# A change to a kernel

A Trainium2 kernel in raw Bass. Each change is traced through the code before it is run; then its result is given, and at the end why.

## The inputs

From the reference program:

~~~python
D_MODEL = 1024
BATCH = 1
SEQ = 1024
DEPTH = 1
DEC_BATCH = 1
DEC_SEQ = 32
PAST_LEN = 128
CHUNK = 64
D_MIX = D_MODEL
W_A = D_MIX // 2
W_B = D_MIX - W_A
LRU_BLOCKS = 8
LRU_BW = W_A // LRU_BLOCKS
CONV_W = 4
LRU_C = 8.0
H_B = 4
DK = W_B // H_B
DV = W_B // H_B
N_ADA = 6
PEER_HEADS = 8
N_KEYS = 128
N_EXPERTS = N_KEYS * N_KEYS
D_QUERY = 256
PEER_TOPK = 16
PEER_BLOCK = 128
EPS = 1e-6
OFF_XA = 0
OFF_GA = OFF_XA + W_A
OFF_Q = OFF_GA + W_A
OFF_K = OFF_Q + W_B
OFF_V = OFF_K + W_B
OFF_O = OFF_V + W_B
OFF_I = OFF_O + W_B
OFF_F = OFF_I + H_B
N_IN = OFF_F + H_B
kernel_name = 'hybrid_rglru_mlstm_peer_stream'
~~~

The reference program's inputs, by name, type and shape:

~~~text
x_prompt: float32 [1, 1024, 1024]
x_sample: float32 [1, 32, 1024]
c_prompt: float32 [1, 1024]
c_sample: float32 [1, 1024]
state_lru_h: float32 [1, 1, 512]
state_lru_conv: float32 [1, 1, 3, 512]
state_mlstm_C: float32 [1, 1, 4, 128, 128]
state_mlstm_n: float32 [1, 1, 4, 128]
state_mlstm_m: float32 [1, 1, 4]
norm1_w: float32 [1, 1024]
ada_w: float32 [1, 1024, 6144]
ada_b: float32 [1, 6144]
w_in: float32 [1, 1024, 3080]
b_in: float32 [1, 3080]
conv_w: float32 [1, 4, 512]
conv_b: float32 [1, 512]
lru_wr: float32 [1, 8, 64, 64]
lru_br: float32 [1, 512]
lru_wi: float32 [1, 8, 64, 64]
lru_bi: float32 [1, 512]
lru_lambda: float32 [1, 512]
mlstm_norm_w: float32 [1, 512]
w_out: float32 [1, 1024, 1024]
norm2_w: float32 [1, 1024]
peer_wq: float32 [1, 1024, 2048]
peer_k1: float32 [1, 128, 128]
peer_k2: float32 [1, 128, 128]
peer_u: float32 [1, 16384, 1024]
peer_v: float32 [1, 16384, 1024]
final_norm_w: float32 [1024]
~~~

## The kernel

This version passes the check below. Parts that the changes do not touch are left out, as marked.

~~~python
from contextlib import ExitStack
import concourse.bass as bass
from concourse import mybir
F32 = mybir.dt.float32
BF16 = mybir.dt.bfloat16
I32 = mybir.dt.int32
U32 = mybir.dt.uint32
ALU = mybir.AluOpType
ACT = mybir.ActivationFunctionType
AXX = mybir.AxisListType.X
P = 128
D = 1024
KD = D // P
SEQ, DEC = 1024, 32
T = SEQ + DEC
NT = SEQ // P + 1
# ... lines 17 to 19 left out
PAD = CONV_W - 1
LRU_C = 8.0
H_B = 4
DK = P
N_IN = 2 * W_A + 4 * W_B + 2 * H_B
HEADS, TOPK = 8, 16
GROUPS = P // DEC
S_STEPS = HEADS // GROUPS
TILE_SLOTS = HEADS * TOPK
RING = 8
N_SLOTS = (NT - 1) * TILE_SLOTS + S_STEPS * TOPK
DQ = 256
# ... lines 32 to 37 stand in the diff
NEG = -1.0e30
NEG_MAX = -3.0e38
S_AT = 5
K_ROUTE, K_GATE, K_W, K_FIN = 13, 2, 3, 3
# ... lines 42 to 44 left out
OUTS = [(1, SEQ, D), (1, DEC, D), (1, 1, W_A), (1, 1, PAD, W_A), (1, 1, H_B, DK, DK), (1, 1, H_B, DK),
        (1, 1, H_B), (1, 1, W_A), (1, 1, PAD, W_A), (1, 1, H_B, DK, DK), (1, 1, H_B, DK), (1, 1, H_B)]
def rows(t):
    return P if t < NT - 1 else DEC
# ... lines 49 to 51 left out
def build(nc, A, outs):
    with ExitStack() as ctx:
# ... lines 54 to 57 left out
        mod_dram = nc.dram_tensor("mod_dram", (2, 6 * D), F32, kind="Internal").ap()
        top_dram = nc.dram_tensor("top_dram", (H_B, T), F32, kind="Internal").ap()
        x1_dram = nc.dram_tensor("x1_dram", (T, D), F32, kind="Internal").ap()
        r_hT = sb("r_hT", [P, KD * T])
        r_qk = sb("r_qk", [P, NT * D])
        r_vo = sb("r_vo", [P, NT * (4 * 129 + 512)])
        r_yT = sb("r_yT", [P, KD * T])
        r_w = sb("r_w", [P, 12288])
        r_wq = sb("r_wq", [P, 4 * 516])
        ident = sb("ident", [P, P])
        ones = sb("ones", [P, P])
# ... lines 69 to 77 left out
        r_qs = sb("r_qs", [P, HEADS * DEC])
        hT = r_hT[:, :].rearrange("p (k t) -> p k t", k=KD)
        xin = r_vo[:, 0:NT * D].rearrange("p (t d) -> p t d", t=NT)
        ada = [a.rearrange("p (k n) -> p k n", k=KD) for a in (
            r_w[:, 0:4096], r_w[:, 4096:8192], r_w[:, 8192:12288], r_qk[:, 4096:8192])]
        ada_half = [r_w[:, 8192 + i * 2048:10240 + i * 2048].rearrange("p (k n) -> p k n", k=4) for i in range(2)]
# ... lines 84 to 91 stand in the diff
        yT = r_yT[:, :].rearrange("p (k t) -> p k t", k=KD)
        lru = [r_vo[:, i * XL:(i + 1) * XL] for i in range(8)] + [r_yT[:, 4 * T + i * XL:4 * T + (i + 1) * XL] for i in range(3)]
        xpad, ga, uu = lru[0:2], lru[2:4], lru[4:6]
        rr, ii, aa, dd, pp = lru[6], lru[7], lru[8], lru[9], lru[10]
        wv = r_w[:, 4096:8192].rearrange("p (k n) -> p k n", k=KD)
        wo = r_w[:, 8192:12288].rearrange("p (k n) -> p k n", k=KD)
        vext = r_vo[:, 0:NT * 516].rearrange("p (t h e) -> p t h e", t=NT, h=H_B)
        og = r_vo[:, NT * 516:NT * 1028].rearrange("p (t n) -> p t n", t=NT)
        ra = [r_yT[0:8, (4 + i) * T:(5 + i) * T] for i in range(4)]
        zif, fro, aro, mro = ra[0], ra[1][0:H_B], ra[2][0:H_B], ra[3][0:H_B]
        top_b = r_yT[:, 4 * T:8 * T].rearrange("p (h t) -> p h t", h=H_B)
        wst, nmr, wkr = (r_w[0:H_B, i * T:(i + 1) * T] for i in range(3))
# ... lines 104 to 106 left out
        yTB = [r_hT[:, a:a + 512].rearrange("p (h t) -> p h t", h=H_B) for a in (7360, 2592)]
        kwj = r_hT[:, 512:640]
        g1p, sh2b, a2b = hT[:, 3:5, 484:996], hT[:, 5:7, 484:996], r_wr[:, :]
        cst = r_wq[:, :].rearrange("p (b h e) -> p b h e", b=4, h=H_B)
        wout = r_w[:, 4096:12288].rearrange("p (c k n) -> p c k n", c=2, k=KD)
        xr = r_w[:, 0:3072].rearrange("p (s d) -> p s d", s=3)
        g1s = r_w[:, 3072:4096].rearrange("p (c n) -> p c n", c=2)
        h2 = r_qk[:, :].rearrange("p (t d) -> p t d", t=NT)
        wq_half = [r[:, 0:8192].rearrange("p (h k n) -> p h k n", h=4, k=KD) for r in (r_vo, r_hT)]
# ... lines 116 to 118 left out
        h2T = r_wq[:, 0:2 * D].rearrange("p (b k c) -> p b k c", b=2, k=KD)
# ... lines 120 to 139 left out
        g2b, fwb = r_wr[:, :], r_vo[:, 8192:8192 + D]
        h2Ts = r_hT[:, 8192:8192 + KD * DEC].rearrange("p (k c) -> p k c", k=KD)
        qs = [r_yT[:, 4096:4096 + HEADS * DEC], r_qs[:, :]]
        g2s = h2[0:DEC, 0, :]
        fdump = udump[0]
        at = [0]
        def col(n):
            at[0] += n
            return prm[:, at[0] - n:at[0]]
# ... lines 149 to 151 left out
        bif = col(1)
# ... lines 153 to 157 left out
        wif = col(64).rearrange("p (k n) -> p k n", k=KD)
# ... lines 159 to 173 left out
        wcr = col(NT)
        wcd = col(36).rearrange("p (c h) -> p c h", c=NT)
        wcb = col(36).rearrange("p (c h) -> p c h", c=NT)
# ... lines 177 to 183 stand in the diff
        nc8 = lt2
        assert at[0] <= 552, at[0]
        ra2 = sb("colsx", [P, NT * 16])
        colT = ra2[:, :].rearrange("p (t a h) -> p t a h", t=NT, a=4)
        nwb = r_wq[:, 3 * 516:3 * 516 + W_B]
        bvo = r_wr[:, :].rearrange("p (n w) -> p n w", n=2)
        ps = ctx.enter_context(nc.psum_tensor("ps", [P, 8, 512], F32))
# ... lines 191 to 194 left out
        half_ld, half_done, late_ld = ([sem(f"{n}{i}") for i in range(2)] for n in ("half_ld", "half_done", "late_ld"))
        ada_mm, mod_ev = sem("ada_mm"), sem("mod_ev")
        mod_st = [sem(f"mod_st{i}") for i in range(2)]
# ... lines 198 to 201 left out
        vo_ld, wout_ld = [sem("v_ld"), sem("o_ld")], [sem(f"wout_ld{c}") for c in range(2)]
        n2_ld = [sem(f"n2_ld{i}") for i in range(2)]
        z_mm, z_ev, lg_mm, lg_ev = (sem(n) for n in ("z_mm", "z_ev", "lg_mm", "lg_ev"))
# ... lines 205 to 213 left out
        h_rt, y_ready, y_tr, y_ev = sem("h_rt"), sem("y_ready"), sem("y_tr"), sem("y_ev")
        top_done, top_st, top_ld, d_cut, og_t = (sem(n) for n in ("top_done", "top_st", "top_ld", "d_cut", "og_t"))
        bc_ld, bcp_ld, o_ev = sem("bc_ld"), sem("bcp_ld"), sem("o_ev")
        xr_ld = [sem(f"xr_ld{i}") for i in range(3)]
        x1_st = [sem(f"x1_st{i}") for i in range(3)]
        o_mm, x1_ready, x1_sq, x1_rt, h2_ready, h2_tr, h2_ev = (sem(n) for n in (
            "o_mm", "x1_ready", "x1_sq", "x1_rt", "h2_ready", "h2_tr", "h2_ev"))
# ... lines 221 to 244 left out
            def link(self, ins):
                self.mark(ins)
                self.need()
# ... lines 248 to 257 left out
        def each_tile(eng, tile):
# ... lines 259 to 262 left out
            tile(NT - 2, 1, P, DEC)
            tile(NT - 1, 0, DEC, None)
# ... lines 265 to 268 left out
        x_rows = [A["x_prompt"][0, t * P:(t + 1) * P, :] for t in range(NT - 1)] + [A["x_sample"][0]]
# ... lines 270 to 276 left out
        VO = 51
        units = [(i, n) for i in range(NT - 2) for n in range(2)] + [(i, n) for n in range(2) for i in (NT - 2, NT - 1)]
        vo_bank = [(3, 6, 7, 2)[j % 4] for j in range(14)] + [7, 6, 7, 6]
        def evicted(i, n):
            return VO + units.index((i, n)) + 1
# ... lines 282 to 286 left out
        def _(sp):
            sp.dma_start(prm[:, 0:N_PRM], A["params"]).then_inc(ld_prm, 16)
            bias_rows = A["ada_b"][0].rearrange("(b n) -> b n", b=12)
            for b in range(4):
                sp.dma_start(ada[b], A["ada_w"][b].rearrange("p (k n) -> p k n", k=KD)).then_inc(ada_ld[b], 16)
# ... lines 292 to 294 left out
                if b == 0:
                    sp.dma_start(abias, bias_rows[0:4].partition_broadcast(2)).then_inc(ld_ab, 16)
            def load_z(i):
                if i < 8:
                    sp.wait_ge(ada_mm, 1 + i // 4)
                else:
# ... lines 301 to 306 stand in the diff
                    if b == 4:
                        sp.wait_ge(ada_mm, 3)
                    else:
                        sp.wait_ge(half_done[i], b - 4)
# ... lines 311 to 321 stand in the diff
            load_z(8)
            load_z(9)
            load_ada(5)
# ... lines 325 to 335 left out
            for n, dst in ((1, wo), (0, wv)):
# ... lines 337 to 339 left out
                else:
                    sp.wait_ge(z_mm, 48)
                sp.dma_start(dst, A["w_vo"][n].rearrange("p (k n) -> p k n", k=KD)).then_inc(vo_ld[n], 16)
            for c in range(2):
                sp.wait_ge(z_mm, VO + 16 + 2 * c)
                sp.dma_start(wout[:, c], A["w_out"][c].rearrange("p (k n) -> p k n", k=KD)).then_inc(wout_ld[c], 16)
            def load_wq(h):
                sp.dma_start(wqs[h], A["peer_wq"][h].rearrange("p (k n) -> p k n", k=KD)).then_inc(wq_ld[h], 16)
# ... lines 348 to 360 left out
            sp.wait_ge(o_mm, 2 * NT)
# ... lines 362 to 364 left out
            sp.dma_start(g2b, mod_dram[0, 5 * D:6 * D].partition_broadcast(P)).then_inc(g2_ld, 16)
            sp.dma_start(fwb, A["final_norm_w"].partition_broadcast(P)).then_inc(g2_ld, 16)
            for s in range(3):
                sp.wait_ge(x1_st[s], 48)
            x1_t = x1_dram[0:SEQ].rearrange("(t p) d -> t p d", p=P)
            y_t = outs[0][0].rearrange("(t p) d -> t p d", p=P)
            def finish(t, r, src, dst):
                sp.dma_start(x1s[0:r], src).then_inc(x1_ld, 16)
                sp.wait_ge(y_out, t + 1)
                sp.dma_start(dst, h2[0:r, t, :]).then_inc(y_st, 16)
# ... lines 375 to 378 left out
            sp.dma_start(g2s, mod_dram[1, 5 * D:6 * D].partition_broadcast(DEC)).then_inc(g2_ld, 16)
            finish(NT - 2, P, x1_t[NT - 2], y_t[NT - 2])
            finish(NT - 1, DEC, x1_dram[SEQ:T], outs[1][0])
            sp.wait_ge(y_st, 16 * NT)
        @block.gpsimd
        def _(pool):
            ch = Chain(pool, pool_step)
            for m, v in ((ident[:, :], 0.0), (seleye[:, :, :], 0.0), (ones[:, :], 1.0), (ssq, 1.0), (ssqh, 1.0), (ssq2, 1.0)):
# ... lines 387 to 392 left out
                           allow_small_or_imprecise_dtypes=True).then_inc(consts, 1)
            pool.dma_start(kTt[:, :, :], A["peer_kT"]).then_inc(kt_ld, 16)
            pool.dma_start(r_wr[:, :], A["lru_wri"]).then_inc(ld_wri, 16)
# ... lines 396 to 404 stand in the diff
            pool.dma_start(fro, zif[H_B:2 * H_B, :]).then_inc(f_ld, 16)
            pool.dma_start(cst[:, 2, :, 0:DK], A["state_mlstm_C"][0, 0].rearrange("h k v -> k h v")).then_inc(st_ld, 16)
            pool.dma_start(cst[:, 2, :, DK:DK + 1], A["state_mlstm_n"][0, 0].rearrange("h (k j) -> k h j", j=1),
                           allow_slow_non_contiguous=True).then_inc(st_ld, 16)
            def store(dst, src):
                n_out[0] += 16
                pool.dma_start(dst, src, allow_slow_non_contiguous=True).then_inc(out_st, 16)
# ... lines 412 to 421 left out
            def mod_rows(dst, c, s, n, done):
                src = mod_dram[s, c * D:(c + 1) * D].partition_broadcast(n)
                pool.dma_start(dst[0:n], src if dst is a2b else src.rearrange("p (c n) -> p c n", c=2)).then_inc(done, 16)
            def store_state(s, b):
                store(outs[4 + 5 * s][0, 0].rearrange("h k v -> k h v"), cst[:, b, :, 0:DK])
                store(outs[5 + 5 * s][0, 0].rearrange("h (k j) -> k h j", j=1), cst[:, b, :, DK:DK + 1])
# ... lines 428 to 433 left out
            pool.dma_start(top_b, top_dram[:, :].partition_broadcast(P)).then_inc(top_ld, 16)
# ... lines 435 to 440 left out
            cut_future(1)
            pool.wait_ge(c_upd, 1)
            store_state(1, 1)
# ... lines 444 to 450 stand in the diff
            cut_future(3)
            store_x1(0)
            cut_future(4)
            pool.wait_ge(h2_ready, 1)
            mod_rows(a2b, 4, 0, P, bcp_ld)
            mod_rows(sh2b, 3, 0, P, bcp_ld)
# ... lines 457 to 464 left out
            pool.wait_ge(o_mm, 2 * NT)
            table = A["peer_uv"]
# ... lines 467 to 486 left out
        def _(pe):
            def ada_block(b):
                pe.wait_ge(ada_ld[b], 16)
                if b >= 2:
                    pe.wait_ge(mod_ev, b - 1)
                out = ps[0:2, b % 2, :]
                for k in range(KD):
                    m = nc.tensor.matmul(out, csil[:, :, k], ada[b][:, k, :], start=k == 0, stop=k == KD - 1)
                m.then_inc(ada_mm, 1)
# ... lines 496 to 503 stand in the diff
            for b in range(4):
                ada_block(b)
            pe.wait_ge(mod_ev, 4)
# ... lines 507 to 521 left out
            unit = [0]
            def z_bank():
                u = unit[0]
                unit[0] += 1
                if u >= 4:
                    pe.wait_ge(z_ev, u - 3)
                return u % 4
            gunit = [0]
            nblk = 0
            for b in lb:
                if b[0] == "G":
# ... lines 533 to 536 left out
                    for w in (wrd, wid):
                        for g in range(3):
                            if gunit[0] >= 3:
                                pe.wait_ge(lg_ev, gunit[0] - 2)
# ... lines 541 to 547 left out
                for g, (c0, n) in enumerate(ZG):
# ... lines 549 to 553 left out
                    bank = z_bank()
                    for k in range(KD):
                        m = nc.tensor.matmul(ps[:, bank, 0:n], wblk[:, nblk % 8, k, :], hT[:, k, c0:c0 + n],
                                             start=k == 0, stop=k == KD - 1)
                    m.then_inc(z_mm, 1)
                nblk += 1
# ... lines 560 to 571 stand in the diff
                pe.wait_ge(lg_ev, 24)
                for t in range(NT):
                    r = rows(t)
                    for a, row in enumerate((wst, nmr, wkr, aro)):
                        nc.tensor.transpose(ps[0:r, 4, (t * 4 + a) * 4:(t * 4 + a) * 4 + 4], row[:, t * P:t * P + r],
                                            ident[0:H_B, 0:H_B])
                nc.tensor.matmul(ps[:, 4, 160:196], ones[0:H_B, :], wcd[0:H_B], start=True, stop=True).then_inc(row_tr, 1)
            def value_gate(j):
                i, n = units[j]
# ... lines 581 to 588 stand in the diff
                    pe.wait_ge(lg_ev, 24)
# ... lines 590 to 596 stand in the diff
                m.then_inc(z_mm, 1)
# ... lines 598 to 604 stand in the diff
                r = rows(t)
                if i >= 1:
                    pe.wait_ge(p_ready, i)
# ... lines 608 to 610 left out
            def products(i):
# ... lines 612 to 621 left out
                for h in range(H_B):
                    dst = ps[:, 5, h * 129:h * 129 + 129] if h < 3 else ps[:, 4, 258:387]
                    m = nc.tensor.matmul(dst, kw[0:r, h, :], vext[0:r, t, h, :], start=True, stop=True)
                m.then_inc(c_mm, 1)
            def heads(i):
# ... lines 627 to 631 left out
                else:
                    pe.wait_ge(z_ev, VO + 14)
                pe.wait_ge(p_ready, i + 1)
                for h in range(H_B):
                    dst = ps[0:r, 2, h * 129:h * 129 + 129] if h < 3 else ps[0:r, 3, 0:129]
                    m = nc.tensor.matmul(dst, prob[i % 2][0:r, h, 0:r], vext[0:r, t, h, :], start=True, stop=True)
# ... lines 638 to 641 left out
                src = t % 2 if t < NT - 1 else 2
                for h in range(H_B):
                    dst = ps[0:r, 3, 129 + h * 129:258 + h * 129] if h < 2 else ps[0:r, 4, (h - 2) * 129:(h - 1) * 129]
                    m = nc.tensor.matmul(dst, qk[:, t, 0, h, 0:r], cst[:, src, h, :], start=True, stop=True)
                m.then_inc(i_mm, 1)
            def turn_y(i):
# ... lines 648 to 650 left out
                if i >= 1:
                    pe.wait_ge(y_ev, i)
                for j in range(4):
                    m = nc.tensor.transpose(ps[:, 1, j * P:j * P + r], og[0:r, t, j * P:(j + 1) * P], ident[0:r, 0:r])
                m.then_inc(y_tr, 1)
            def project(i, c):
# ... lines 657 to 668 stand in the diff
                                         start=k == 0, stop=k == KD - 1)
                m.then_inc(o_mm, 1)
            turn_keys(0)
            products(0)
# ... lines 673 to 681 stand in the diff
                if i >= 2:
                    project(i - 2, 1)
                else:
                    value_gate(15 + 2 * i)
# ... lines 686 to 688 left out
            def turn(t, j, r):
# ... lines 690 to 692 left out
                for k in range(4):
                    m = nc.tensor.transpose(ps[:, 7, k * P:k * P + r],
                                            h2[0:r, t, (4 * j + k) * P:(4 * j + k + 1) * P], ident[0:r, 0:r])
                m.then_inc(h2_tr, 1)
            def turn_sample():
                pe.wait_ge(h2_ev, 2)
                pe.wait_ge(h2_ready, 1)
                for k in range(KD):
                    m = nc.tensor.transpose(ps[:, 7, k * DEC:(k + 1) * DEC], h2[0:DEC, NT - 1, k * P:(k + 1) * P],
                                            ident[0:DEC, 0:DEC])
                m.then_inc(s_tr, 1)
            def query(t, h, p):
# ... lines 705 to 713 left out
                if h == S_AT:
                    if t == 0:
                        pe.wait_ge(s_ev, 1)
                    for c in range(2):
                        for k in range(KD):
                            mm = nc.tensor.matmul(ps[:, 4, 2 * P + c * DEC:2 * P + (c + 1) * DEC],
# ... lines 720 to 744 left out
            pe.wait_ge(o_ev, 2 * (NT - 3) + 2)
# ... lines 746 to 752 left out
            pe.wait_ge(o_ev, 2 * (NT - 2) + 1)
# ... lines 754 to 759 left out
            pe.wait_ge(o_ev, 2 * NT)
# ... lines 761 to 776 left out
        def _(act):
# ... lines 778 to 802 left out
            unit = 0
            def evac_z(b):
                nonlocal unit
                kind, j, cb = blk(b)
                if kind == "xa":
                    dst, off = xpad[j % 2], PAD
                    if j >= 2:
                        act.wait_ge(conv_done, j - 1)
                elif kind == "ga":
                    dst, off = ga[j % 2], 0
                    if j >= 2:
                        act.wait_ge(lru_y, 2 * (j - 1))
                else:
                    dst = qk[:, :, 0 if kind == "q" else 1, j, :]
                scale, bias = (DK ** -0.5, binq[:, j:j + 1]) if kind == "q" else (1.0, binT[:, cb:cb + 1])
                for c0, n in ZG:
                    act.wait_ge(z_mm, unit + 1)
                    full = min(n, SEQ - c0)
                    z, zs = ps[:, unit % 4, 0:full], ps[:, unit % 4, full:n]
                    if kind in ("xa", "ga"):
                        prompt, sample = dst[:, off + c0:off + c0 + full], dst[:, off + SEQ + PAD:off + PAD + T]
                    else:
                        z = z.rearrange("p (t n) -> p t n", n=P)
                        prompt, sample = dst[:, c0 // P:(c0 + full) // P, :], dst[:, NT - 1, 0:DEC]
                    m = nc.scalar.activation(prompt, z, ACT.Identity, scale=scale, bias=bias)
                    if full < n:
                        m = nc.scalar.activation(sample, zs, ACT.Identity, scale=scale, bias=bias)
                    m.then_inc(z_ev, 1)
                    unit += 1
            def gates(f):
                if f:
                    act.wait_ge(lru_scan, f)
                for w, (dst, bias) in enumerate(((rr, hbr), (ii, hbi))):
                    for g in range(3):
                        v = f * 6 + w * 3 + g
                        act.wait_ge(lg_mm, v + 1)
                        nc.scalar.activation(dst[:, g * LG:(g + 1) * LG], ps[:, 4 + v % 3, 0:LG], ACT.Tanh, scale=0.5,
                                             bias=bias[:, f:f + 1]).then_inc(lg_ev, 1)
            def decays(f):
                act.wait_ge(lg_ev, 6 * f + 3)
                if f:
                    act.wait_ge(lru_scan, f)
                nc.scalar.activation(aa[:, 0:UL], rr[:, 0:UL], ACT.Exp, scale=nc4[:, f:f + 1], bias=nc4[:, f:f + 1])
                ch.link(nc.scalar.activation(dd[:, 0:UL], rr[:, 0:UL], ACT.Exp, scale=nc8[:, f:f + 1], bias=nc8[:, f:f + 1]))
                nc.scalar.activation(rr[:, 0:UL], rr[:, 0:UL], ACT.Tanh, scale=c4[:, f:f + 1],
                                     bias=c4[:, f:f + 1]).then_inc(lru_ac, 1)
# ... lines 849 to 855 left out
            for b in lb:
                if b[0] != "G":
                    evac_z(b)
# ... lines 859 to 869 stand in the diff
                act.wait_ge(z_ev, evicted(i, 1))
                nc.scalar.activation(og[0:r, t, :], og[0:r, t, :], ACT.Tanh, scale=0.5).then_inc(og_t, 1)
            act.wait_ge(f_abs, 1)
# ... lines 873 to 880 left out
            def decay_exp(i):
# ... lines 882 to 888 left out
                for h in range(H_B):
                    m = nc.scalar.activation(decay[0:r, h, 0:r], top_b[0:r, h, t * P:t * P + r], ACT.Exp, scale=-1.0,
                                             bias=colT[0:r, t, 3, h:h + 1])
# ... lines 892 to 907 left out
            def head_roots(i):
                r = rows(ORDER[i])
                act.wait_ge(h_sq, 4 * i + 4)
                nc.scalar.activation(ssqh[0:r, 4 * i:4 * i + 4], ssqh[0:r, 4 * i:4 * i + 4], ACT.Sqrt, scale=1.0 / DK,
                                     bias=epsc[0:r]).then_inc(h_rt, 1)
            def turned_y(i):
                r = rows(ORDER[i])
                act.wait_ge(y_tr, i + 1)
                if i >= 2:
                    act.wait_ge(o_mm, 2 * i - 2)
                nc.scalar.activation(yTB[i % 2][:, :, 0:r], ps[:, 1, :].rearrange("p (j t) -> p j t", j=4)[:, :, 0:r],
                                     ACT.Copy).then_inc(y_ev, 1)
            def x1_norm(i):
# ... lines 921 to 923 left out
                nc.scalar.activation(h2[0:r, t, :], xr[0:r, i % 3, :], ACT.Square, accum_out=ssq2[0:r, i:i + 1]).then_inc(x1_sq, 1)
            def x1_root(i):
                r = rows(ORDER[i])
                act.wait_ge(x1_sq, i + 1)
                nc.scalar.activation(ssq2[0:r, i:i + 1], ssq2[0:r, i:i + 1], ACT.Sqrt, scale=1.0 / D,
                                     bias=epsc[0:r]).then_inc(x1_rt, 1)
# ... lines 930 to 980 left out
            def norm(m):
                act.wait_ge(r_mm, m + 2)
                act.wait_ge(r_cp, m + 1)
                nc.scalar.activation(qrt, ps[:, 6, 0:1], ACT.Sqrt, scale=1.0 / DQ, bias=epsc).then_inc(q_rt, 1)
            def softmax(m):
                act.wait_ge(p_in, m + 1)
                nc.scalar.activation(pexp, sv, ACT.Exp, scale=qrs, bias=nsv0, accum_out=psm).then_inc(p_exp, 1)
            wch = Chain(act, w_step)
            def weight(t, h, r, j):
# ... lines 990 to 997 left out
                wch.link(nc.scalar.activation(wc[:, i:i + 1], th[:, i:i + 1], ACT.Identity, scale=gd[:, i:i + 1],
                                              bias=gd[:, i:i + 1]))
# ... lines 1000 to 1040 left out
        def _(dve):
# ... lines 1042 to 1046 left out
            link(V.tensor_scalar(ce, ce, 1.0, None, ALU.add))
            link(V.reciprocal(ce, ce))
            V.tensor_tensor(csil, cT, ce, ALU.mult).then_inc(c_silu, 1)
            def mod_row(b):
                dve.wait_ge(ada_mm, b + 1)
                V.tensor_tensor(modrow[:, b % 4, :], ps[0:2, b % 2, :], abias[:, b, :], ALU.add).then_inc(mod_ev, 1)
# ... lines 1053 to 1056 left out
            V.tensor_scalar(ssq, ssq, 1.0 / D, EPS, ALU.mult, ALU.add).then_inc(x_sq, 1)
# ... lines 1058 to 1065 left out
            for s in range(2):
                m = V.scalar_tensor_tensor(mul1[:, s, :], modT[:, 1, :, s], 1.0, n1T, ALU.add, ALU.mult)
# ... lines 1068 to 1072 left out
            def evict_x(t):
                r, s = rows(t), stream(t)
                dve.wait_ge(x_tr, 2 * t + 1)
                for k in range(4):
                    m = V.tensor_scalar(hT[:, k, t * P:t * P + r], ps[:, 4 + 2 * (t % 2), k * P:k * P + r], mul1[:, s, k:k + 1],
                                        modT[:, 0, k, s:s + 1], ALU.mult, ALU.add)
# ... lines 1079 to 1093 stand in the diff
                    i = k // 4
                    if k % 4 == 0:
                        dve.wait_ge(half_ld[i], 16 * (b - 3))
                    for s in range(2):
                        w, c = ada_half[i][:, k % 4, :], csil[:, s, k:k + 1]
                        if k == 0:
                            m = V.tensor_scalar(acc[s], w, c, None, ALU.mult)
                        else:
                            m = V.scalar_tensor_tensor(acc[s], w, c, acc[s], ALU.mult, ALU.add)
# ... lines 1103 to 1107 left out
                    else:
                        m.then_inc(half_done[i], 1)
                        dve.wait_ge(half_done[i], b - 3)
# ... lines 1111 to 1119 stand in the diff
                link(V.tensor_scalar(w, y, 2.0, None, ALU.add))
                link(V.reciprocal(w, w))
                link(V.tensor_tensor(y, y, w, ALU.mult))
                link(V.tensor_tensor(w, y, y, ALU.mult))
                link(V.tensor_scalar(p, w, LOG1P[-1], None, ALU.mult))
                for c in reversed(LOG1P[:-1]):
                    link(V.scalar_tensor_tensor(p, p, c, w, ALU.add, ALU.mult))
                link(V.scalar_tensor_tensor(p, p, 1.0, y, ALU.add, ALU.mult))
# ... lines 1128 to 1131 left out
            link(V.tensor_tensor(c4, c4, lt1, ALU.add))
# ... lines 1133 to 1140 left out
            for i in range(2):
                link(V.memset(xpad[i][:, 0:PAD], 0.0))
                link(V.memset(ga[i][:, SEQ:SEQ + PAD], 0.0))
            V.tensor_scalar(binq, binT[:, 8:12], DK ** -0.5, None, ALU.mult).then_inc(c8_ready, 1)
            def conv(f):
                x, u = xpad[f % 2], uu[f % 2][:, 0:UL]
                link(V.tensor_copy(x[:, PAD + SEQ:2 * PAD + SEQ], cv0[:, f, :]))
                dve.wait_ge(z_ev, 3 * (zblocks.index(f"xa{f}") + 1))
                link(V.tensor_scalar(u, x[:, 0:UL], convw[:, 0, f:f + 1], convb[:, f:f + 1], ALU.mult, ALU.add))
                for k in range(1, CONV_W):
                    link(V.scalar_tensor_tensor(u, x[:, k:k + UL], convw[:, k, f:f + 1], u, ALU.mult, ALU.add))
                link(V.tensor_copy(cvn[:, 0, f, :], x[:, SEQ:SEQ + PAD]))
                V.tensor_copy(cvn[:, 1, f, :], x[:, UL:XL]).then_inc(conv_done, 1)
            def gate_values(f):
                i, u = ii[:, 0:UL], uu[f % 2][:, 0:UL]
                dve.wait_ge(lg_ev, 6 * f + 6)
                link(V.scalar_tensor_tensor(i, i, 1.0, u, ALU.add, ALU.mult))
            def inner(f):
                th, d, p, g = rr[:, 0:UL], dd[:, 0:UL], pp[:, 0:UL], ga[f % 2][:, 0:UL]
                dve.wait_ge(z_ev, 3 * (zblocks.index(f"ga{f}") + 1))
                link(V.tensor_tensor(p, g, g, ALU.mult))
                link(V.tensor_scalar(p, p, GELU_C, 1.0, ALU.mult, ALU.add))
                link(V.tensor_tensor(p, p, g, ALU.mult))
                dve.wait_ge(lru_ac, f + 1)
                V.scalar_tensor_tensor(d, d, 1.0, th, ALU.add, ALU.mult).then_inc(lru_d3, 1)
            def outer(f):
                i, a, d, p, u, g = ii[:, 0:UL], aa[:, 0:UL], dd[:, 0:UL], pp[:, 0:UL], uu[f % 2][:, 0:UL], ga[f % 2][:, 0:UL]
                s0 = SEQ + PAD
                dve.wait_ge(lru_d4a, 2 * f + 1)
                link(V.scalar_tensor_tensor(p, p, 1.0, g, ALU.add, ALU.mult))
# ... lines 1171 to 1173 left out
                link(V.tensor_tensor_scan(u[:, 0:SEQ], a[:, 0:SEQ], i[:, 0:SEQ], 0.0, ALU.mult, ALU.add))
                V.tensor_tensor_scan(u[:, s0:UL], a[:, s0:UL], i[:, s0:UL], h0T[:, f:f + 1], ALU.mult, ALU.add).then_inc(lru_scan, 1)
                dve.wait_ge(lru_scan, f + 1)
                link(V.tensor_copy(hl[:, 0, f:f + 1], u[:, SEQ - 1:SEQ]))
                link(V.tensor_copy(hl[:, 1, f:f + 1], u[:, UL - 1:UL]))
                V.scalar_tensor_tensor(yT[:, f, 0:SEQ], u[:, 0:SEQ], 0.5, p[:, 0:SEQ], ALU.mult, ALU.mult).then_inc(lru_y, 1)
                V.scalar_tensor_tensor(yT[:, f, SEQ:T], u[:, s0:UL], 0.5, p[:, s0:UL], ALU.mult, ALU.mult).then_inc(lru_y, 1)
# ... lines 1181 to 1194 left out
                    ada_part(6 + 2 * f)
            def evict_unit(j):
                i, n = units[j]
# ... lines 1198 to 1203 stand in the diff
                V.tensor_tensor(vext[0:r, t, :, 0:DK] if n == 0 else og[0:r, t, :], z, b, ALU.add).then_inc(z_ev, 1)
                if n == 0:
                    link(V.memset(vext[0:r, t, :, DK:DK + 1], 1.0))
# ... lines 1207 to 1209 left out
            def gate_out(i):
# ... lines 1211 to 1213 left out
                link(V.scalar_tensor_tensor(og[0:r, t, :], og[0:r, t, :], 1.0, nwb[0:r, :], ALU.add, ALU.mult))
            dve.wait_ge(f_ld, 16)
            dve.wait_ge(z_mm, 48)
# ... lines 1217 to 1221 left out
            dve.wait_ge(z_ev, 51)
            evict_vo(0)
            for t in range(NT):
                c = slice(t * P, t * P + rows(t))
                link(V.tensor_tensor_scan(wst[:, c], ones[0:H_B, 0:rows(t)], fro[:, c], 0.0, ALU.mult, ALU.add))
            link(V.tensor_tensor(aro, zif[0:H_B, :], wst, ALU.subtract))
            link(V.memset(mprev[0:H_B, 0:1], 0.0))
            evict_vo(1)
            for t in range(NT):
                c, e = slice(t * P, t * P + rows(t)), t * P + rows(t)
                link(V.tensor_tensor_scan(mro[:, c], aro[:, c], aro[:, c], mprev[0:H_B, t:t + 1], ALU.max, ALU.max))
                nxt = mprev[0:H_B, t + 1:t + 2] if t < NT - 2 else mend[0:H_B, stream(t):stream(t) + 1]
                link(V.tensor_tensor(nxt, wst[:, e - 1:e], mro[:, e - 1:e], ALU.add))
# ... lines 1235 to 1242 left out
            for t in range(NT):
                c = slice(t * P, t * P + rows(t))
# ... lines 1245 to 1260 left out
            V.tensor_copy(colT[0:DEC, NT - 1], ps[0:DEC, 4, 16 * (NT - 1):16 * NT].rearrange("p (a h) -> p a h", a=4)).then_inc(col_ready, 1)
# ... lines 1262 to 1280 left out
            def carry(i):
                t = ORDER[i]
                src, dst = (t % 2, (t + 1) % 2) if t < NT - 1 else (2, 1)
# ... lines 1284 to 1290 left out
                for h in range(H_B):
                    add = ps[:, 5, h * 129:h * 129 + 129] if h < 3 else ps[:, 4, 258:387]
                    m = V.scalar_tensor_tensor(cst[:, dst, h, :], cst[:, src, h, :], wcb[:, t, h:h + 1], add, ALU.mult, ALU.add)
# ... lines 1294 to 1298 left out
            def mixed_heads(i):
# ... lines 1300 to 1304 left out
                for h in range(H_B):
                    old = ps[0:r, 3, 129 + h * 129:258 + h * 129] if h < 2 else ps[0:r, 4, (h - 2) * 129:(h - 1) * 129]
                    m = V.scalar_tensor_tensor(n[0:r, h, :], old, colT[0:r, t, 0, h:h + 1], n[0:r, h, :], ALU.mult, ALU.add)
# ... lines 1308 to 1312 left out
                link(V.scalar_tensor_tensor(den[0:r], n[0:r, :, DK], -1.0, n[0:r, :, DK], ALU.mult, ALU.max))
                link(V.tensor_tensor(den[0:r], den[0:r], colT[0:r, t, 1, :], ALU.max))
                link(V.reciprocal(rden[0:r], den[0:r]))
                V.tensor_tensor(hh[0:r], n[0:r, :, 0:DK],
                                rden[0:r].unsqueeze(2).broadcast_to([r, H_B, DK]), ALU.mult).then_inc(h_ready, 1)
                dve.wait_ge(h_ready, i + 1)
            def gated(i):
# ... lines 1320 to 1323 left out
                for h in range(H_B):
                    m = V.scalar_tensor_tensor(og[0:r, t, h * P:(h + 1) * P], hh[0:r, h, :],
                                               rsth[0:r, 4 * i + h:4 * i + h + 1], og[0:r, t, h * P:(h + 1) * P], ALU.mult, ALU.mult)
                m.then_inc(y_ready, 1)
            def projected(i, c):
                t = ORDER[i]
                r = rows(t)
                g1 = g1s if t == NT - 1 else g1p
# ... lines 1332 to 1337 stand in the diff
                t = ORDER[i]
                r = rows(t)
                dve.wait_ge(o_ev, 2 * i + 2)
                dve.wait_ge(xr_ld[i % 3], 16 * (i // 3 + 1))
                V.tensor_tensor(xr[0:r, i % 3, :], xr[0:r, i % 3, :], h2[0:r, t, :], ALU.add).then_inc(x1_ready, 1)
            def scaled(i):
# ... lines 1344 to 1349 left out
                link(V.scalar_tensor_tensor(h2[0:r, t, :], xr[0:r, i % 3, :], rstd2[0:r, i:i + 1], a2b[0:r], ALU.mult, ALU.mult))
                b = h2[0:r, t, :].rearrange("p (c n) -> p c n", c=2)
                V.tensor_tensor(b, b, sh2b[0:r], ALU.add).then_inc(h2_ready, 1)
            keys(0)
            weights(0)
            for i in range(NT):
                if i + 1 < NT:
                    keys(i + 1)
# ... lines 1358 to 1366 stand in the diff
                if i >= 1:
                    gated(i - 1)
# ... lines 1369 to 1374 stand in the diff
                    evict_unit(15 + 2 * i)
                if i < 3:
                    gate_out(3 + 2 * i)
# ... lines 1378 to 1386 left out
            s2 = [slice(c * P, (c + 1) * P) for c in range(2)]
            half = [slice(c * TOPK, (c + 1) * TOPK) for c in range(2)]
            lo = [slice(c * TOPK, c * TOPK + 8) for c in range(2)]
            hi = [slice(c * TOPK + 8, c * TOPK + 16) for c in range(2)]
# ... lines 1391 to 1410 left out
            def next_places():
# ... lines 1412 to 1415 left out
                rc.mark(V.tensor_tensor(cand.rearrange("p (a b) -> p a b", a=TOPK),
                                        top[:, 0:TOPK].unsqueeze(2).broadcast_to([P, TOPK, TOPK]),
                                        top[:, TOPK:2 * TOPK].unsqueeze(1).broadcast_to([P, TOPK, TOPK]), ALU.add))
# ... lines 1419 to 1456 left out
            def experts(h):
# ... lines 1458 to 1462 left out
                V.scalar_tensor_tensor(gidx_t[:, h, :], e12[:, half[0]], float(P), e12[:, half[1]],
                                       ALU.mult, ALU.add).then_inc(idx_ready, 1)
# ... lines 1465 to 1490 left out
            def final_square(t, r):
# ... lines 1492 to 1494 left out
                V.tensor_scalar(frs[0:r], fss[0:r], 1.0 / D, EPS, ALU.mult, ALU.add).then_inc(f_var, 1)
# ... lines 1496 to 1589 left out
            final_sum(NT - 1, 0, DEC)
            final_square(NT - 1, DEC)
            final_scale(NT - 1, DEC)
def kernel(**inputs):
    import numpy as _np
# ... lines 1595 to 1597 left out
    arrays, A = {}, {}
    laid = dict(inputs)
    u, v = laid.pop("peer_u"), laid.pop("peer_v")
    laid["peer_uv"] = _np.concatenate([_np.asarray(u)[0], _np.asarray(v)[0]], axis=1)
    col = lambda a, n: _np.asarray(a).reshape(n, P).T
    win = _np.asarray(laid.pop("w_in"))[0].reshape(KD, P, N_IN)
    params = _np.zeros((P, N_PRM), _np.float32)
    parts = [col(laid.pop("c_prompt")[0], KD), col(laid.pop("c_sample")[0], KD), col(laid.pop("norm1_w")[0], KD),
             col(laid["b_in"][0, 0:2048], 16), _np.zeros((P, 1), _np.float32),
             _np.concatenate([col(w, FT) for w in _np.asarray(laid.pop("conv_w"))[0]], axis=1)]
    parts += [col(laid.pop(nm)[0], FT) for nm in ("conv_b", "lru_br", "lru_bi", "lru_lambda")]
    parts += [col(laid.pop("state_lru_h")[0, 0], FT),
# ... lines 1610 to 1616 stand in the diff
    for i, nm in enumerate(("lru_wr", "lru_wi")):
        w = _np.asarray(laid.pop(nm))[0].reshape(FT, 2, 64, 64)
        for half in range(2):
            wri[i, half, :, :, half, :] = w[:, half].transpose(1, 0, 2)
    laid["lru_wri"] = wri.transpose(1, 2, 0, 3, 4, 5).reshape(P, 2 * FT * P)
    laid["ada_w"] = _np.asarray(laid["ada_w"])[0].reshape(KD, P, 12, 512).transpose(2, 1, 0, 3).reshape(12, P, KD * 512)
    laid["w_lin"] = win[:, :, 0:2048].reshape(KD, P, 16, P).transpose(2, 1, 0, 3).reshape(16, P, D)
    laid["w_vo"] = win[:, :, 2048:3072].reshape(KD, P, 2, 512).transpose(2, 1, 0, 3).reshape(2, P, KD * 512)
    laid["w_out"] = _np.asarray(laid["w_out"])[0].reshape(KD, P, 2, 512).transpose(2, 1, 0, 3).reshape(2, P, KD * 512)
    laid["peer_wq"] = _np.asarray(laid["peer_wq"])[0].reshape(KD, P, HEADS, DQ).transpose(2, 1, 0, 3).reshape(HEADS, P, KD * DQ)
    laid["peer_kT"] = _np.stack([_np.asarray(laid.pop(nm))[0].T for nm in ("peer_k1", "peer_k2")], axis=1)
    for name, a in laid.items():
        a = _np.ascontiguousarray(a)
        arrays[f"in_{name}"] = a
        A[name] = nc.dram_tensor(f"in_{name}", a.shape, mybir.dt.from_np(a.dtype), kind="ExternalInput").ap()
    outs = [nc.dram_tensor(f"out_{i}", s, F32, kind="ExternalOutput").ap() for i, s in enumerate(OUTS)]
    build(nc, A, outs)
    r = _run(nc, [arrays], core_ids=[0])
    return tuple(r.results[0][f"out_{i}"] for i in range(len(OUTS)))
~~~

## The check

Each version is built for the chip and then run in the instruction-level simulator with its race detector on. The run must end, and the outputs must be finite and agree with the reference within bounds. A version can fail by a data race, a semaphore race, a deadlock, NaN or inf, wrong values, a read of memory that it has not written, or a refusal by the build. The simulator fills memory that was never written with NaN and refuses most reads of bytes that still belong to an earlier tile.

## Change 1, to the kernel above

~~~diff
--- before.py
+++ after.py
@@ -32,6 +32,7 @@
 EPS = 1e-6
 N_PRM = 162
 ZG = [(0, 384), (384, 384), (768, 288)]
+QT = T // 4
 XL = PAD + SEQ + PAD + DEC
 UL = XL - PAD
 LG = UL // 3
@@ -84,8 +85,7 @@
         abias = r_yT[0:2, 2048:4096].rearrange("p (b n) -> p b n", b=4)
         modrow = r_yT[0:2, 0:2048].rearrange("p (b n) -> p b n", b=4)
         acc = [r_yT[:, 7424 + s * 512:7936 + s * 512] for s in range(2)]
-        late_bias = [r_wq[0:2, i * 512:(i + 1) * 512] for i in range(2)]
-        late_row = [r_wq[0:2, 1024:1536], r_vo[0:2, 8704:9216]]
+        late_bias, late_row = ([r_wq[:, a + i * 256:a + (i + 1) * 256] for i in range(2)] for a in (0, 512))
         sq_junk = r_qk[:, 0:1024]
         wblk = r_w[:, 0:8192].rearrange("p (s k n) -> p s k n", s=8, k=KD)
         qk = r_qk[:, :].rearrange("p (t a h n) -> p t a h n", t=NT, a=2, h=H_B)
@@ -177,7 +177,6 @@
         den = col(4)
         rden = col(4)
         epsc = col(1)
-        pick2 = col(4)
         sel32 = col(DEC)
         ssq2 = col(NT)
         rstd2 = col(NT)
@@ -301,6 +300,9 @@
                     sp.wait_ge(z_mm, 3 * (i - 7))
                 sp.dma_start(wblk[:, i % 8], A["w_lin"][blk(zblocks[i])[2]].rearrange("p (k n) -> p k n", k=KD))\
                     .then_inc(w_ld[i % 8], 16)
+            def spread(dst, src, done):
+                for q in range(2):
+                    sp.dma_start(dst[64 * q:64 * q + 64], src[256 * q:256 * q + 256].partition_broadcast(64)).then_inc(done, 16)
             def load_ada(b):
                 w = A["ada_w"][b].rearrange("p (k n) -> p k n", k=KD)
                 for i in range(2):
@@ -311,11 +313,10 @@
                     sp.dma_start(ada_half[i], w[:, 4 * i:4 * i + 4, :]).then_inc(half_ld[i], 16)
                 if b >= 6:
                     sp.wait_ge(mod_ev, b - 1)
-                sp.dma_start(late_bias[b % 2], bias_rows[b].partition_broadcast(2)).then_inc(late_ld[b % 2], 16)
+                spread(late_bias[b % 2], bias_rows[b], late_ld[b % 2])
                 if b in (8, 9):
-                    sp.wait_ge(mod_st[b % 2], 32)
-                    sp.dma_start(late_row[b % 2], A["norm2_w"][0, (b - 8) * 512:(b - 7) * 512].partition_broadcast(2))\
-                        .then_inc(n2_ld[b % 2], 16)
+                    sp.wait_ge(mod_st[b % 2], 64)
+                    spread(late_row[b % 2], A["norm2_w"][0, (b - 8) * 512:(b - 7) * 512], n2_ld[b % 2])
             for i in range(8):
                 load_z(i)
             load_ada(4)
@@ -396,9 +397,11 @@
             pool.dma_start(nwb[:, :], A["mlstm_norm_w"][0].partition_broadcast(P)).then_inc(ld_nw, 16)
             for b in range(4, 12):
                 pool.wait_ge(mod_ev, b + 1)
-                pool.dma_start(mod_dram[:, b * 512:(b + 1) * 512], late_row[b % 2]).then_inc(mod_st[b % 2], 16)
+                for q in range(2):
+                    pool.dma_start(mod_dram[:, b * 512 + q * 256:b * 512 + (q + 1) * 256],
+                                   late_row[b % 2][64 * q:64 * q + 64:32, :]).then_inc(mod_st[b % 2], 16)
             for s in range(2):
-                pool.wait_ge(mod_st[s], 64)
+                pool.wait_ge(mod_st[s], 128)
             pool.wait_ge(lg_mm, 24)
             pool.dma_start(r_wr[:, :], A["b_in"][0, 2048:2048 + 2 * W_B].partition_broadcast(P)).then_inc(ld_wri, 16)
             pool.wait_ge(z_ev, 51)
@@ -444,7 +447,7 @@
             assert n_out[0] == SAMPLE_STORES, n_out[0]
             cut_future(2)
             pool.wait_ge(z_ev, VO + 2 * NT)
-            mod_rows(g1s, 2, 1, DEC, bc_ld)
+            mod_rows(g1s, 2, 1, P, bc_ld)
             mod_rows(g1p, 2, 0, P, bc_ld)
             mod_rows(a2b, 4, 1, DEC, bc_ld)
             mod_rows(sh2b, 3, 1, DEC, bc_ld)
@@ -496,8 +499,9 @@
             def ada_sum(b):
                 pe.wait_ge(half_done[1], b - 3)
                 pe.wait_ge(mod_ev, b)
-                for s in range(2):
-                    m = nc.tensor.matmul(ps[0:2, 7, :], pick2[:, 2 * s:2 * s + 2], acc[s], start=s == 0, stop=s == 1)
+                for j in range(4):
+                    m = nc.tensor.matmul(ps[32 * j:32 * j + 32, 7, 0:256], ones[:, 0:32],
+                                         acc[j % 2][:, 256 * (j // 2):256 * (j // 2) + 256], start=True, stop=True)
                 m.then_inc(ada_mm, 1)
             pe.wait_ge(consts, 1)
             pe.wait_ge(c_silu, 1)
@@ -560,12 +564,12 @@
                 if b in sums:
                     ada_sum(sums[b])
             pe.wait_ge(ld_prm, 16)
-            for c0, n in ZG:
-                bank = z_bank()
-                for k in range(KD):
-                    m = nc.tensor.matmul(ps[0:8, bank, 0:n], wif[:, k, :], hT[:, k, c0:c0 + n],
+            bank = z_bank()
+            for k in range(KD):
+                for j in range(4):
+                    m = nc.tensor.matmul(ps[32 * j:32 * j + 8, bank, 0:QT], wif[:, k, :], hT[:, k, j * QT:(j + 1) * QT],
                                          start=k == 0, stop=k == KD - 1)
-                m.then_inc(z_mm, 1)
+            m.then_inc(z_mm, 3)
             ROWS_AT = 11
             def turn_rows():
                 pe.wait_ge(row_exp, 1)
@@ -581,8 +585,10 @@
                 t, bank = ORDER[i], vo_bank[j]
                 r, w = rows(t), (wv, wo)[n]
                 prior = [p for p in range(j) if vo_bank[p] == bank]
+                if bank == 6 and j == 5:
+                    pe.wait_ge(lg_ev, 24)
                 if prior:
-                    pe.wait_ge(z_ev, VO + prior[-1] + 1)
+                    pe.wait_ge(z_ev, VO + max(prior[-1] + 1, 2))
                 elif bank == 7:
                     pe.wait_ge(mod_ev, 12)
                 elif bank == 6:
@@ -590,7 +596,15 @@
                 else:
                     pe.wait_ge(z_ev, 48 if bank == 3 else VO)
                 if i == 0:
-                    pe.wait_ge(vo_ld[n], 16)
+                    pe.wait_ge(vo_ld[0], 16)
+                    pe.wait_ge(vo_ld[1], 16)
+                    for k in range(KD):
+                        for j in range(4):
+                            m = nc.tensor.matmul(ps[32 * j:32 * j + 32, bank, 0:256], hT[:, k, SEQ:T],
+                                                 (wv, wo)[j // 2][:, k, 256 * (j % 2):256 * (j % 2) + 256],
+                                                 start=k == 0, stop=k == KD - 1)
+                    m.then_inc(z_mm, 2)
+                    return
                 for k in range(KD):
                     m = nc.tensor.matmul(ps[0:r, bank, :], hT[:, k, t * P:t * P + r], w[:, k, :],
                                          start=k == 0, stop=k == KD - 1)
@@ -598,7 +612,8 @@
             for j in range(14):
                 if j == ROWS_AT:
                     turn_rows()
-                value_gate(j)
+                if j != 1:
+                    value_gate(j)
             pe.wait_ge(col_ready, 2)
             def turn_keys(i):
                 t = ORDER[i]
@@ -657,12 +672,22 @@
                 t = ORDER[i]
                 r = rows(t)
                 if i == 0:
-                    pe.wait_ge(wout_ld[c], 16)
+                    pe.wait_ge(wout_ld[0], 16)
+                    pe.wait_ge(wout_ld[1], 16)
                     pe.wait_ge(z_ev, VO + 2 * NT)
+                    pe.wait_ge(y_ev, 1)
+                    for k in range(KD):
+                        y = yT[:, k, SEQ:T] if k < 4 else yTB[0][:, k - 4, 0:DEC]
+                        for j in range(4):
+                            m = nc.tensor.matmul(ps[32 * j:32 * j + 32, 6, 0:256], y,
+                                                 wout[:, j // 2, k, 256 * (j % 2):256 * (j % 2) + 256],
+                                                 start=k == 0, stop=k == KD - 1)
+                    m.then_inc(o_mm, 2)
+                    return
                 pe.wait_ge(y_ev, i + 1)
                 bank = project_bank(i, c)
                 if bank >= 6 and i >= 1:
-                    pe.wait_ge(o_ev, 2 * i - 1 + c)
+                    pe.wait_ge(o_ev, max(2 * i - 1 + c, 2))
                 for k in range(KD):
                     y = yT[:, k, t * P:t * P + r] if k < 4 else yTB[i % 2][:, k - 4, 0:r]
                     m = nc.tensor.matmul(ps[0:r, bank, :], y, wout[:, c, k, :],
@@ -673,9 +698,9 @@
             for i in range(NT):
                 if i + 1 < NT:
                     turn_keys(i + 1)
-                if i >= 2:
+                if i >= 3:
                     project(i - 2, 0)
-                else:
+                elif i < 2:
                     value_gate(14 + 2 * i)
                 if i + 1 < NT:
                     products(i + 1)
@@ -859,11 +884,11 @@
                 for fn, f in after.get(b, []):
                     fn(f)
             act.wait_ge(lru_y, 2 * FT)
-            for c0, n in ZG:
-                act.wait_ge(z_mm, unit + 1)
-                nc.scalar.activation(zif[:, c0:c0 + n], ps[0:8, unit % 4, 0:n], ACT.Identity,
-                                     bias=bif[0:8]).then_inc(z_ev, 1)
-                unit += 1
+            act.wait_ge(z_mm, unit + 3)
+            for j in range(4):
+                m = nc.scalar.activation(zif[:, j * QT:(j + 1) * QT], ps[32 * j:32 * j + 8, unit % 4, 0:QT], ACT.Identity,
+                                         bias=bif[32 * j:32 * j + 8])
+            m.then_inc(z_ev, 3)
             def open_gate(i):
                 t = ORDER[i]
                 r = rows(t)
@@ -1079,15 +1104,15 @@
                 m.then_inc(x_evd, 1)
             def late_mod_row(b):
                 dve.wait_ge(ada_mm, b + 1)
-                dve.wait_ge(late_ld[b % 2], 16 * (b // 2 - 1))
+                dve.wait_ge(late_ld[b % 2], 32 * (b // 2 - 1))
                 if b >= 6:
-                    dve.wait_ge(mod_st[b % 2], 16 * (b // 2 - 2))
+                    dve.wait_ge(mod_st[b % 2], 32 * (b // 2 - 2))
                 if b in (8, 9):
-                    link(V.tensor_tensor(late_bias[b % 2], ps[0:2, 7, :], late_bias[b % 2], ALU.add))
-                    dve.wait_ge(n2_ld[b % 2], 16)
+                    link(V.tensor_tensor(late_bias[b % 2], ps[:, 7, 0:256], late_bias[b % 2], ALU.add))
+                    dve.wait_ge(n2_ld[b % 2], 32)
                     V.scalar_tensor_tensor(late_row[b % 2], late_bias[b % 2], 1.0, late_row[b % 2], ALU.add, ALU.mult).then_inc(mod_ev, 1)
                 else:
-                    V.tensor_tensor(late_row[b % 2], ps[0:2, 7, :], late_bias[b % 2], ALU.add).then_inc(mod_ev, 1)
+                    V.tensor_tensor(late_row[b % 2], ps[:, 7, 0:256], late_bias[b % 2], ALU.add).then_inc(mod_ev, 1)
             def ada_part(b):
                 dve.wait_ge(ada_mm, b)
                 for k in range(KD):
@@ -1111,9 +1136,6 @@
                         ch.need()
             for t in range(NT):
                 evict_x(t)
-            link(V.memset(pick2, 0.0))
-            link(V.memset(pick2[:, 0:1], 1.0))
-            link(V.memset(pick2[:, 3:4], 1.0))
             link(V.memset(epsc, EPS))
             V.scalar_tensor_tensor(lt1, lam, -1.0, lam, ALU.mult, ALU.max).then_inc(lam_abs, 1)
             def log1p(y, w, p):
@@ -1198,6 +1220,18 @@
                 t = ORDER[i]
                 r = rows(t)
                 dve.wait_ge(z_mm, VO + j + 1)
+                if i == 0:
+                    for q in range(2):
+                        p = slice(64 * n + 32 * q, 64 * n + 32 * q + 32)
+                        z, b = ps[p, vo_bank[0], 0:256], bvo[p, n, 256 * q:256 * q + 256]
+                        if n == 0:
+                            z, b = (x.rearrange("p (h e) -> p h e", h=2) for x in (z, b))
+                        m = V.tensor_tensor(vext[0:DEC, t, 2 * q:2 * q + 2, 0:DK] if n == 0 else og[0:DEC, t, 256 * q:256 * q + 256],
+                                            z, b, ALU.add)
+                    m.then_inc(z_ev, 1)
+                    if n == 0:
+                        link(V.memset(vext[0:DEC, t, :, DK:DK + 1], 1.0))
+                    return
                 z, b = ps[0:r, vo_bank[j], :], bvo[0:r, n, :]
                 if n == 0:
                     z, b = (x.rearrange("p (h e) -> p h e", h=H_B) for x in (z, b))
@@ -1332,6 +1366,13 @@
                 if i == 0 and c == 0:
                     dve.wait_ge(bc_ld, 64)
                 dve.wait_ge(o_mm, 2 * i + c + 1)
+                if i == 0:
+                    for q in range(2):
+                        p, n = slice(64 * c + 32 * q, 64 * c + 32 * q + 32), slice(256 * q, 256 * q + 256)
+                        m = V.tensor_tensor(h2[0:DEC, t, c * 512 + 256 * q:c * 512 + 256 * q + 256], ps[p, 6, 0:256],
+                                            g1s[p, c, n], ALU.mult)
+                    m.then_inc(o_ev, 1)
+                    return
                 V.tensor_tensor(h2[0:r, t, c * 512:(c + 1) * 512], ps[0:r, project_bank(i, c), :], g1[0:r, c, :],
                                 ALU.mult).then_inc(o_ev, 1)
             def residual(i):
@@ -1358,9 +1399,9 @@
                 carry(i)
                 if i >= 1:
                     mixed_heads(i - 1)
-                if i >= 2:
+                if i >= 3:
                     projected(i - 2, 0)
-                else:
+                elif i < 2:
                     evict_unit(14 + 2 * i)
                 if i + 1 < NT:
                     weights(i + 1)
@@ -1369,6 +1410,8 @@
                 if i >= 3:
                     scaled(i - 3)
                 if i >= 2:
+                    if i == 2:
+                        projected(0, 0)
                     projected(i - 2, 1)
                     residual(i - 2)
                 else:
@@ -1610,7 +1653,8 @@
               _np.asarray(laid.pop("state_lru_conv"))[0, 0].reshape(PAD, FT, P).transpose(2, 1, 0).reshape(P, FT * PAD),
               _np.zeros((P, NT), _np.float32), win[:, :, 3072:3080].transpose(1, 0, 2).reshape(P, 64)]
     params[:, :] = _np.concatenate(parts, axis=1)
-    params[0:8, 40] = _np.asarray(laid["b_in"])[0, 3072:3080]
+    for j in range(4):
+        params[32 * j:32 * j + 8, 40] = _np.asarray(laid["b_in"])[0, 3072:3080]
     params[0:H_B, 97] = _np.asarray(laid.pop("state_mlstm_m"))[0, 0]
     laid["params"] = params
     wri = _np.zeros((2, 2, 64, FT, 2, 64), _np.float32)
~~~

### Trace

1. Hunks in order.
 - `QT` = 1056/4 = 264.
 - `late_bias` moves to r_wq columns 0:256 and 256:512, `late_row` to 512:768 and 768:1024, on 128 partitions.
 - `pick2` goes.
 - `spread` issues two DMAs per late load, and the mod_st waits double.
 - Pool stores two pieces per block.
 - g1s is loaded on P partitions.
 - `ada_sum` uses four column tiles in bank 7.
 - Forget/input gates use four tiles in one bank, z_mm += 3; the ACT side matches, z_ev += 3.
 - `value_gate(0)` does both sample units in bank 3 (z_mm += 2), and j = 1 is skipped.
 - `project` at i = 0 does both halves in bank 6 (o_mm += 2), and the project/projected schedule changes at i = 2.
 - `late_mod_row` reads `ps[:, 7, 0:256]` on all partitions, and `evict_unit` and `projected` at i = 0 read by quadrant.
 - params column 40 is repeated at four partition starts.

2. Layout of the late rows. `ada_sum` tile j writes partitions 32j..32j+31, columns 0:256, from `acc[j % 2]`, half j//2. Stream s, half q thus sits at partition 64q+32s. `spread` puts half q of the bias on 64q..64q+63, which fits. The store reads `late_row[b % 2][64 * q:64 * q + 64:32, :]`, partitions 64q and 64q+32, as rows 0 and 1 of `mod_dram[:, ...]`. The partition step is in dim 0, where a DMA takes its partition. `ones[:, 0:32]` is [128, 32], so each output row is the column sum. `ones` is filled on Pool before the `consts` increment on which PE waits.

3. Accumulation bits. The four tiles share bank 7 with start=True each. The Trainium skill's PSUM page states that a first matmul clears the bank only in the quadrants it writes, so no tile disturbs another. The k-outer, j-inner loops keep four groups open in four different quadrants, also independent. Outputs with M = 8 at 32j stay in one quadrant each. Column tiles may share a bank; all use the full row extent.

4. Late semaphore counts. late_ld: b=4 waits 32, b=6 64, b=8 96, b=10 128, at 32 per load. The load for b ≥ 6 follows `mod_ev, b - 1`, so b-2 has been consumed and no later increments fill an earlier wait. mod_st: b=6 waits 32, b=8 64, b=10 96; the store for b waits `mod_ev, b + 1`, so the counts are exact. SP's 64 at b = 8 means blocks 4 and 6 are stored before norm2 overwrites late_row. n2_ld reaches 32 from two DMAs. Pool's last wait is 4·32 = 128. Closed.

5. Does `late_row` at 512:1024 collide with cst? cst[0] is 0:516, cst[1] 516:1032, cst[2] 1032:1548. The state load into cst[2] no longer overlaps it. `carry(0)` writes cst[1] from cst[2]; DVE has by then passed `dve.wait_ge(f_ld, 16)`, which Pool issues after mod_st reaches 128. The initial write of cst[0] is left out. It cannot precede the late biases, since the old `late_bias` also covered those columns in rows 0 and 1. The printed f_ld wait follows the late work on DVE. No printed line shows a race.

6. Removal of `pick2`. Its only printed reader was `ada_sum`. The columns after it shift down by 4, and the assert on 552 only gets looser. The loaded part of params precedes it: column 40 = 8+8+8+16 is still `bif`.

7. Gate rows. `z_bank()` gives u = 48, waits z_ev 45, bank 0. PE reaches z_mm 51; ACT waits unit+3 = 51 and reads `ps[32 * j:32 * j + 8, unit % 4, 0:QT]` with `bif[32 * j:32 * j + 8]`, filled by the new host loop. Four pieces of 264 cover 1056. Output starts at partition 0 and inputs at 32j, all quadrant starts. z_ev goes 48 to 51; printed waiters use 48 or 51. Is an increment of 3 legal? The Trainium skill's main page, under Key Constraints, says compute semaphores increment by 1, though the language text only says they can. A refusal is a small risk.

8. Value gates. Unit 0 waits z_ev 48 (u = 47 was bank 3's last), and both vo_ld. z_mm becomes 53. j=2 bank 7 waits mod_ev 12; j=3 bank 2 waits VO. j=4 bank 3 waits VO+max(1,2)=53, after both evictions. j=5 bank 6 has prior [1], which wrote nothing now; the added `lg_ev, 24` supplies the lost wait. j=8 waits VO+5. The inner `j` shadows the outer but returns.

9. Eviction. For n, q the partitions are 64n+32q, matching tile 2n+q. `bvo[p, n, ...]` comes from a P-wide broadcast, with the same start as the PSUM input. Outputs are [32,2,128] and [32,256]. z_ev rises once per unit, so evicted() holds. PE needs 53 at j=4 and DVE gives it in evict_vo(0) with z_mm already 53: no cycle.

10. Projection. PE at i=2 omits the c=0 call and `project(0, 1)` does both: wout_ld 0 and 1, z_ev VO+18, y_ev 1. VO+18 also frees bank 6 from unit 17. o_mm = 2. DVE runs `projected(0, 0)` then `(0, 1)` at i=2; the waits 1 and 2 are met. Partitions 64c+32q match j = 2c+q, and g1s is P wide. Could P-wide g1s overwrite live data in r_w 3072:4096? wkr lies there on rows 0..3 only, already inside the old 32-row load; wblk is finished. Other views on lines 104 to 106 are unseen.

11. Does `max(2 * i - 1 + c, 2)` deadlock? project(1,0) at PE i=3 waits o_ev 2, given at the end of DVE i=2. DVE needs before it weights(3) and gated(1), served by turn_keys(3), heads(1) and the like from PE iterations up to 2. `turned_y(2)` waits o_mm 2, which project(0,1) reaches, protecting yTB[0]. Removing projected(0,0) from before weights(3) drops only its bc_ld and o_mm waits, and both recur before the first read of g1s. No cycle appears in the printed lines.

12. Weighing. No fault is established. The riskiest new access is the one-bank sharing by both sample units; `pe.wait_ge(z_ev, VO + max(prior[-1] + 1, 2))` and its o_ev twin close it. Remaining doubt lies in the increments of 2 and 3 and in unseen aliases. The forecast is that the version passes.

Verdict before the run: it passes the check (chance of passing: 83 in 100).

### Result

The version passed the check. It also gave the right result on a Trainium2 chip.

## Why change 1 passed

A near version failed with a data race:

~~~text
PsumBankConflict: PSUM bank conflict (core 0): DVE READ(ps) and the earlier PE WRITE(ps) both use PSUM bank 3, partitions 64-95, and nothing orders them: the earlier instruction is PE instruction #648 and engine DVE is only synchronized with PE instructions through #624.
Prior Instruction I-4497 :  PE Matmult out=[dt.float32@ps_set+1536:[[4096, 128], [1, 512]]] in=[dt.float32@r_w_set+7680:[[12288, 128], [1, 512]], dt.float32@r_hT_set+7520:[[8448, 128], [1, 128]]] start_tensor_calc=False stop_tensor_calc=True tile_size=(128, 128) tile_position=(0, 0)  update:S[z_mm]++1
[cut]
~~~

From that version to this one:

~~~diff
--- before.py
+++ after.py
@@ -586,6 +586,8 @@
                 r, w = rows(t), (wv, wo)[n]
                 prior = [p for p in range(j) if vo_bank[p] == bank]
+                if bank == 6 and j == 5:
+                    pe.wait_ge(lg_ev, 24)
                 if prior:
-                    pe.wait_ge(z_ev, VO + prior[-1] + 1)
+                    pe.wait_ge(z_ev, VO + max(prior[-1] + 1, 2))
                 elif bank == 7:
                     pe.wait_ge(mod_ev, 12)
@@ -686,5 +688,5 @@
                 bank = project_bank(i, c)
                 if bank >= 6 and i >= 1:
-                    pe.wait_ge(o_ev, 2 * i - 1 + c)
+                    pe.wait_ge(o_ev, max(2 * i - 1 + c, 2))
                 for k in range(KD):
                     y = yT[:, k, t * P:t * P + r] if k < 4 else yTB[i % 2][:, k - 4, 0:r]
~~~

The easiest place to break is bank 3. `value_gate(0)` now puts both sample units there: tiles 0 and 1 (n = 0) on partitions 0 to 63, tiles 2 and 3 (n = 1) on 64 to 127. The reads are split: `evict_unit(0)` takes the lower half, `evict_unit(1)` the upper, and each adds 1 to z_ev.

The next user of bank 3 is j = 4, with prior [0]. The near version waits `VO + prior[-1] + 1` = 52, which is only the first eviction. This version waits `VO + max(prior[-1] + 1, 2)` = 53.

The message fits j = 4. The matmul reads r_hT+7520 = 7·1056 + 128, the tile at t = 1, and r_w+7680 = 4096 + 7·512, the last k of `wv`. The DVE read on partitions 64-95 is n = 1, q = 0 of `evict_unit(1)`.

The kernel before had unit 1 in bank 6, so 52 was enough. The rule, from the PSUM skill page and the message: accesses by two engines to one bank and quadrant need an order.

The twin `max(2 * i - 1 + c, 2)` guards bank 6 after the joint projection in the same way; its failure is not run. The added `lg_ev, 24` keeps the wait that the skipped j = 1 used to make.

The trace in hindsight. The forecast was right. Step 8 decided it: "j=4 bank 3 waits VO+max(1,2)=53, after both evictions", the line whose absence gave the conflict; step 12 names it as the riskiest place.

Some steps lean on left-out lines. Step 9 takes both first evictions from `evict_vo(0)`, whose body is not printed. Step 5 infers when cst[0] is first written. Step 10 leaves the unseen views open, and step 11 needs `project_bank` to know which waits apply.

The result settles step 7's doubt for this kernel: increments of 3 and 2 built, passed and gave the right result on the chip. No deadlock or harmful alias showed in these runs.

To carry over. When two outputs are packed into different quadrants of one PSUM bank but are still evicted separately, check that the next full-height matmul into that bank waits for the last eviction, not for the one tied to the unit that nominally owned the bank. Check also that a skipped unit's waits are made elsewhere.
